# A change to a kernel

A Trainium2 kernel in raw Bass. Each change is traced through the code before it is run; then its result is given, and at the end why.

## The inputs

From the reference program:

~~~python
D_MODEL = 1024
BATCH = 1
SEQ = 512
DEPTH = 2
CHUNK = 64
GLA_HEADS = 4
GLA_DK = 64
GLA_DV = 128
GLA_GATE_RANK = 16
GLA_TAU = 16.0
SB_HEADS = 8
SB_DIM = 64
SB_BLOCK = 128
C_HEADS = 16
C_KV_HEADS = 4
C_DIM = 64
SWA_WINDOW = 128
N_WIN_CHUNKS = SWA_WINDOW // CHUNK
T5_BUCKETS = 32
T5_MAX_DIST = 128
D_FF = 2816
CONV_WIDTH = 3
EPS = 1e-6
AB_SPLITS = [GLA_HEADS * GLA_DK, GLA_HEADS * GLA_DK, GLA_HEADS * GLA_DV,
             GLA_HEADS * GLA_DV, GLA_GATE_RANK,
             SB_HEADS * SB_DIM, SB_HEADS * SB_DIM, SB_HEADS * SB_DIM]
AB_IN = sum(AB_SPLITS)
AB_OUT_IN = GLA_HEADS * GLA_DV + SB_HEADS * SB_DIM
C_SPLITS = [C_HEADS * C_DIM, C_KV_HEADS * C_DIM, C_KV_HEADS * C_DIM]
C_IN = sum(C_SPLITS)
kernel_name = "hybrid_gla_stickbreak_swa_convffn"
_drawn_inputs = setup_inputs
def setup_inputs(seed: int = 0) -> dict:
    key = jax.random.key(seed)
    ks = jax.random.split(key, 20)
    n_even = (DEPTH + 1) // 2
    n_odd = DEPTH // 2
    f32 = jnp.float32
    def w(k, shape, fan_in):
        return jax.random.normal(k, shape, f32) * fan_in ** -0.5
    def gain(k, shape):
        return 1.0 + 0.05 * jax.random.normal(k, shape, f32)
    return {
        "x": jax.random.normal(ks[0], (BATCH, SEQ, D_MODEL), f32),
        "norm_mix": gain(ks[1], (DEPTH, D_MODEL)),
        "norm_ffn": gain(ks[2], (DEPTH, D_MODEL)),
        "norm_final": gain(ks[3], (D_MODEL,)),
        "ab_w_in": w(ks[4], (n_even, D_MODEL, AB_IN), D_MODEL),
        "ab_w_gate2": w(ks[5], (n_even, GLA_GATE_RANK, GLA_HEADS * GLA_DK), GLA_GATE_RANK),
        "ab_b_gate": 0.1 * jax.random.normal(ks[6], (n_even, GLA_HEADS * GLA_DK), f32),
        "ab_gla_norm": gain(ks[7], (n_even, GLA_HEADS * GLA_DV)),
        "ab_w_out": w(ks[8], (n_even, AB_OUT_IN, D_MODEL), AB_OUT_IN),
        "c_w_qkv": w(ks[9], (n_odd, D_MODEL, C_IN), D_MODEL),
        "c_sinks": 0.5 * jax.random.normal(ks[10], (n_odd, C_HEADS), f32),
        "c_w_out": w(ks[11], (n_odd, C_HEADS * C_DIM, D_MODEL), C_HEADS * C_DIM),
        "rel_bias": 0.5 * jax.random.normal(ks[12], (T5_BUCKETS, C_HEADS), f32),
        "ffn_w_up": w(ks[13], (DEPTH, D_MODEL, 2 * D_FF), D_MODEL),
        "ffn_conv_w": w(ks[14], (DEPTH, CONV_WIDTH, 2 * D_FF), CONV_WIDTH),
        "ffn_conv_b": 0.01 * jax.random.normal(ks[15], (DEPTH, 2 * D_FF), f32),
        "ffn_w_down": w(ks[16], (DEPTH, D_FF, D_MODEL), D_FF),
    }
def setup_inputs(seed=0):
    import zlib
    import numpy as np
    out = dict(_drawn_inputs(seed))
    spreads = {}
    factors = {'ab_b_gate': 2.734, 'c_sinks': 8.0, 'ffn_conv_b': 5.589}
    for name, (base, spread) in spreads.items():
        noise = np.random.default_rng([zlib.crc32(name.encode()), seed]).standard_normal(out[name].shape)
        drawn = base * np.exp(spread * noise) if base else spread * noise
        out[name] = __import__('jax').numpy.asarray(drawn.astype(out[name].dtype))
    for name, factor in factors.items():
        out[name] = (out[name] * factor).astype(out[name].dtype)
    return out
~~~

## The kernel

This version passes the check below. Parts that the changes do not touch are left out, as marked.

~~~python
from contextlib import ExitStack
import numpy as np
import concourse.bass as bass
from concourse import mybir
F32 = mybir.dt.float32
F32R = mybir.dt.float32r
BF16 = mybir.dt.bfloat16
ACT = mybir.ActivationFunctionType
ALU = mybir.AluOpType
AX = mybir.AxisListType
P = 128
T = 512
D = 1024
KC = D // P
TT = T // P
LAYERS = 2
CHUNK = 64
NCH = T // CHUNK
# ... lines 19 to 22 left out
CH, CKV, CD = 16, 4, 64
# ... lines 24 to 27 left out
RAW = 4
SPL = 2
UC = KC * P
MIX0 = ([("qb", 0), ("kb", 0)] + [("vb", i) for i in range(4)]
        + [("qb", 1), ("kb", 1), ("kg", 0), ("kg", 1), ("kg", 2), ("qb", 2), ("kb", 2), ("qb", 3)]
# ... lines 33 to 39 stand in the diff
DN = (6, 6, 5, 5)
DOFF = (0, 6, 12, 17)
U_OUT0 = N0
U_UP0 = U_OUT0 + KC
U_DN0 = U_UP0 + UP
U_MIX1 = U_DN0 + 4 * KC
U_OUT1 = U_MIX1 + N1
U_UP1 = U_OUT1 + KC
U_DN1 = U_UP1 + UP
U_END = U_DN1 + 4 * KC
def parts_of(units):
    return [("unit", u, (q, q + 1)) for u in units for q in range(8)]
def joined(seq):
    out = []
    for step in seq:
        if out and step[0] == "unit" == out[-1][0] and step[1] == out[-1][1]:
            out[-1] = ("unit", step[1], (out[-1][2][0], step[2][1]))
        else:
            out.append(step)
    return out
# ... lines 60 to 66 left out
def mix0_order():
    def unit(name, i=0):
        return parts_of([MIX0.index((name, i))])
    def ev(name, i=0):
        return [(name, i, None)]
    def cut(name, i, *steps):
        parts, at = [], 0
        for q, step in zip(steps[::2], steps[1::2]):
            parts += unit(name, i)[at:q] + ev(step)
# ... lines 76 to 78 left out
    seq = q[:4] + k[:4] + ev("sq", 0) + q[4:] + ev("sq", 1) + k[4:]
    seq += unit("vb", 0) + ev("ssq") + cut("vb", 1, 6, "rinv")
    seq += cut("vb", 2, 4, "z", 6, "z_exp") + ev("z_ln") + cut("vb", 3, 4, "z_soft")
    fill = sum((parts_of([u]) for u in range(6, N0)), [])
    for at, name, i in reversed(GLA_AT):
        fill[at:at] = ev(name, i)
    def take(n):
        got = []
        while fill and (n or fill[0][0] != "unit"):
            n -= fill[0][0] == "unit"
            got.append(fill.pop(0))
        return got
    seq += take(SB_PARTS[0][0]) + ev("sfx")
    for h in range(1, SH):
        before, to_exp, to_ln, to_soft, to_sfx = SB_PARTS[h]
        pair_before = ev("pv", h // 2 - 1) if h % 2 == 0 else []
        seq += take(before) + ev("z", h) + pair_before + take(to_exp) + ev("z_exp", h) + take(to_ln) + ev("z_ln", h)
        seq += take(to_soft) + ev("z_soft", h) + take(to_sfx) + ev("sfx", h)
    seq += take(SB_PARTS[SH][0]) + ev("pv", SH // 2 - 1) + take(len(fill))
    seq = with_splits(seq)
    seq += [("out", 0, (4, 5, 6)), ("out", 1, (4, 5, 6)), ("out", 0, (7,)), ("out", 1, (7,)),
            ("out", 0, (0, 1, 2, 3)), ("out", 1, (0, 1, 2, 3))]
    return joined(seq)
def with_splits(seq):
    out = []
    for step in seq:
        out.append(step)
        if step[0] == "unit" and step[2][1] == 8:
            out.append(("split", step[1], None))
    return out
SW_SPLIT = (4, 4, 4, 4, 4, 4, 4, 4, 4)
SW_PARTS = ((2, 2, 1, 8), (0, 2, 1, 9), (0, 2, 1, 6), (0, 2, 1, 6), (0, 2, 1, 7), (0, 2, 1, 6), (4, 2))
def mix1_order():
    def ev(name, i=0):
        return [(name, i, None)]
    def whole(u):
        return parts_of([u]) + ev("split", u)
    seq = whole(0) + ev("ssq") + whole(1) + parts_of([2])[:3] + ev("rinv") + parts_of([2])[3:]
    fill = []
    for u in range(3, N1):
        fill += parts_of([u])[:SW_SPLIT[u - 3]] + ev("split", u - 1) + parts_of([u])[SW_SPLIT[u - 3]:]
    fill += ev("split", N1 - 1)
    def take(n):
        got = []
        while fill and (n or fill[0][0] != "unit"):
            n -= fill[0][0] == "unit"
            got.append(fill.pop(0))
        return got
    for n in range(6):
# ... lines 128 to 140 stand in the diff
S_SINK = S_CONV + LAYERS * UP * 4
S_END = S_SINK + CH // 2
ZOFF = (0, 512, 1024, 896)
ZW = (512, 384, 256, 128)
ZN = 1280
def trunk(nc, xT, w_mix0, w_mix1, w_up, w_down, small, wg2, bias, out):
    ctx = ExitStack()
    with ctx:
# ... lines 149 to 153 left out
        h_hi = sb("h_hi", [P, KC, T], F32R)
        h_lo = sb("h_lo", [P, KC, T], F32R)
        w_raw = [sb(f"w_raw{r}", [P, UC]) for r in range(RAW)]
        w_hi = [sb(f"w_hi{s}", [P, UC], F32R) for s in range(SPL)]
        w_lo = [sb(f"w_lo{s}", [P, UC], F32R) for s in range(SPL)]
# ... lines 159 to 197 left out
        dec = s0("dec", [P, GH // 2, NCH])
# ... lines 199 to 201 left out
        st = [b[:, 0:2, :].rearrange("p a t -> p (a t)").rearrange("p (c v) -> p c v", c=NCH)
# ... lines 203 to 206 left out
        def s1(name, shape, dt=F32):
            return sb(name, shape, dt, m1)
        q1 = s1("q1", [P, KC // 2, NCH, 2, CHUNK])
        k1 = s1("k1", [P, 2, CHUNK + T])
        v1 = s1("v1", [P, TT, CKV * CD])
        v1s = s1("v1s", [P, TT, CKV * CD])
# ... lines 213 to 219 stand in the diff
        ess = [s1(f"es{k}", [P, NCH]) for k in range(2)]
        den = s1("den", [P, NCH])
        rd = s1("rd", [P, NCH])
# ... lines 223 to 228 stand in the diff
        us = [sb(f"us{k}", [P, 2 + T]) for k in range(2)]
        cv = [sb(f"cv{k}", [P, T]) for k in range(4)]
        ps = ctx.enter_context(nc.psum_tensor("ps", [P, 8, T], F32))
        zs = ps[:, 4:7, :].rearrange("p b t -> p (b t)")
        B_O = 7
        B_RES = 4
# ... lines 235 to 238 left out
        B_SC, B_T, B_PV = 2, 4, 6
        w_loaded = [sem(f"w_loaded{r}") for r in range(RAW)]
        w_hi_ready = sem("w_hi_ready")
        w_lo_ready = sem("w_lo_ready")
        unit_done = sem("unit_done")
# ... lines 244 to 261 left out
        a_taken = sem("a_taken")
# ... lines 263 to 302 left out
        c_bias = sem("c_bias")
# ... lines 304 to 335 left out
        def a_before(units, u):
            return sum(n not in B_PARTS for n, _ in units[:u])
        def a_bank0(a):
            return B_Z + a if a < 2 else a % 2
# ... lines 340 to 345 stand in the diff
        def v_tile(tt, n_cols):
            return ps[:, B_PV + tt // 2, (tt % 2) * n_cols:(tt % 2 + 1) * n_cols]
        def b_before(units, u):
            return TT * sum(n in B_PARTS and i == B_PARTS[n] - 1 for n, i in units[:u])
        def b_order(a):
            return (a % 2, 1 - a % 2, 2, 3)
        A_MIX0, B_MIX0 = a_before(MIX0, N0), b_before(MIX0, N0)
# ... lines 353 to 373 left out
        def _(sp):
            def unit(u, r, src, cols=UC):
                sp.wait_ge(w_lo_ready, u - (RAW - 1))
                sp.dma_start(w_raw[r][:, 0:cols], src).then_inc(w_loaded[r], 16)
            def one(t, i):
                return t[bass.ds(i, 1)].rearrange("o p c -> (o p) c")
            for u in range(RAW):
                sp.dma_start(w_raw[u][:, :], w_mix0[u]).then_inc(w_loaded[u], 16)
# ... lines 382 to 385 left out
            with sp.Fori(1, U_UP0 // RAW) as i:
# ... lines 387 to 411 left out
        def _(pool):
# ... lines 413 to 422 left out
            step(g.affine_select(out=ident[:, :], in_=ident[:, :], compare_op=ALU.not_equal, fill=1.0,
# ... lines 424 to 426 left out
            step(g.affine_select(out=negmask[:, :], in_=negmask[:, :], compare_op=ALU.is_ge, fill=0.0,
                                 base=0, pattern=[[-1, P]], channel_multiplier=1))
            step(g.memset(tri_f[:, :], -1.0))
            step(g.affine_select(out=tri_f[:, :], in_=tri_f[:, :], compare_op=ALU.is_ge, fill=0.0,
                                 base=0, pattern=[[-1, P]], channel_multiplier=1))
            step(g.memset(tri16[:, :], 1.0 / TAU))
            step(g.affine_select(out=tri16[:, :], in_=tri16[:, :], compare_op=ALU.is_gt, fill=0.0,
# ... lines 434 to 442 left out
            for half in range(2):
                cols = slice(2 * half, 2 * half + 2)
                pool.wait_ge(var_ready, 2 * LAYERS + half + 1)
                g.tensor_tensor(rinv_col[:, cols], var_col[:, cols], mhalf[:, cols], ALU.pow).then_inc(rcol_ready, 1)
        @block.scalar
        def _(act):
            s = nc.scalar
            def hi(u, gen, r, cols=UC):
# ... lines 451 to 459 stand in the diff
                if not last:
                    s.activation(blk(h_hi, c), blk(x, c), ACT.Copy, scale=gain_at(norm, c)).then_inc(hi_ready, 1)
                s.activation(sq[:, :], blk(x, c), ACT.Square).then_inc(sq_ready, 1)
            def rinv_copy(norm):
                act.wait_ge(rbc_done, norm + 1)
                s.activation(rinv[:, :], ps[:, B_RINV, :], ACT.Copy).then_inc(rinv_ready, 1)
# ... lines 466 to 468 left out
            for c in range(KC):
                if c % 4 == 0:
                    act.wait_ge(w_loaded[c // 4], 16)
                    s.activation(w_hi[c // 4][:, :], w_raw[c // 4][:, :], ACT.Copy).then_inc(w_hi_ready, 1)
# ... lines 473 to 476 left out
                s.activation(h_hi[:, c, :], x[:, c, :], ACT.Copy, scale=gain_at(0, c)).then_inc(hi_ready, 1)
            def b_evac(dst, n_cols, src, tiles):
                for tt in tiles:
                    s.activation(dst[:, tt, :], src(tt, n_cols), ACT.Copy,
                                 scale=rinv_col[:, tt:tt + 1]).then_inc(b_taken, 1)
            for name, i, span in SEQ0:
                if name == "unit":
                    n, part = MIX0[i]
                    if n in B_PARTS and part == B_PARTS[n] - 1:
                        dst, order = {"vb": vb, "va": va, "kg": kg}[n], b_order(a_before(MIX0, i))
                        if span[0] < 4 <= span[1]:
                            act.wait_ge(b_half, b_before(MIX0, i + 1) // TT)
                            b_evac(dst, B_COLS[n], b_tile, order[0:2])
                        if span[1] == 8:
                            act.wait_ge(unit_done, i + 1)
                            b_evac(dst, B_COLS[n], b_tile, order[2:4])
                elif name == "split":
                    hi_static(i + SPL)
# ... lines 495 to 513 left out
                elif name == "pv":
                    act.wait_ge(sb_pv, i + 1)
                    s.activation(oc_hi[:, GH + i, :], ps[:, B_O, :], ACT.Copy).then_inc(oc_hi_ready, 1)
# ... lines 517 to 526 left out
                elif name == "gd":
                    act.wait_ge(g_total, 1)
                    s.activation(dec[:, :, :].rearrange("p a c -> p (a c)"), ps[:, B_G, 0:2 * NCH], ACT.Exp).then_inc(g_exp, 1)
                elif name == "go":
                    act.wait_ge(g_o, i + 1)
                    s.activation(oF[:, 2 * i:2 * i + 2, :].rearrange("p a t -> p (a t)"), g_banks, ACT.Copy).then_inc(g_ocopy, 1)
# ... lines 533 to 539 left out
                elif name == "silu":
                    act.wait_ge(a_taken, a_before(MIX0, MIX0.index(("ra", 2 * i + 1))) + 1)
                    s.activation(raT[:, 2 * i:2 * i + 2, :], raT[:, 2 * i:2 * i + 2, :], ACT.Silu).then_inc(silu_done, 1)
                elif name == "gout":
# ... lines 544 to 552 stand in the diff
                s.activation(gelu_warm[:, :], par[:, 0:1], ACT.Gelu_apprx_tanh).then_inc(warmed, 1)
                def up_hi(i, k, cols=UC):
                    hi(u_up + k + SPL + 4 * i, (u_up + k + SPL) // RAW + i, (u_up + k + SPL) % RAW, cols)
                def mid(i, k):
# ... lines 557 to 567 left out
                def y_hi_part(i, k):
                    act.wait_ge(y_mul, layer * FC + k // 2 + 2 * i + 1)
                    s.activation(blk(y_hi, k // 2 + 2 * i), cv[(k + 1) % 4][:, :], ACT.Copy).then_inc(yhi_ready, 1)
# ... lines 571 to 590 left out
                for k in range(4):
                    up_hi(UP // 4 - 1, k, UC if k < 4 - SPL else DN[k - 4 + SPL] * P)
                    mid(UP // 4 - 1, k)
                    later_stages(UP // 4 - 1, k)
                def down_hi(i, kk, cols):
                    hi(u_dn + kk + SPL + 8 * i, (u_dn + kk + SPL) // RAW + 2 * i, (u_dn + kk + SPL) % RAW, cols)
                for k in range(4, 4 + DRAIN):
                    if k == 3 + DRAIN:
                        down_hi(0, 0, DN[SPL] * P)
                    later_stages(UP // 4 - 1, k)
                def last_hi(k):
                    u = u_dn + 4 * (KC - 1) + k
                    act.wait_ge(w_loaded[u % RAW], 16 * (u // RAW) + 16)
                    act.wait_ge(unit_done, u_dn)
                    s.activation(last_w(h_hi, k), w_raw[u % RAW][:, 0:DN[k] * P], ACT.Copy).then_inc(w_hi_ready, 1)
                def last_squares():
                    for half in range(2):
                        act.wait_ge(x_updated, r0 + KC + half)
# ... lines 609 to 611 left out
                def down_pair(i, final):
                    for kk in range(1, 9):
                        if last and final and 4 <= kk + SPL < 8:
                            last_hi(kk + SPL - 4)
                        elif not final or kk + SPL < 8:
                            down_hi(i, kk, DN[(kk + SPL) % 4] * P)
                        elif next_cols is not None and kk < 8:
                            down_hi(i, kk, next_cols[kk + SPL - 8])
                        if last and final and kk == 7:
                            last_squares()
                        elif kk in (3, 7):
                            norm_tile(norm + 1, kk // 4 + 2 * i, r0 + kk // 4 + 2 * i, last)
# ... lines 624 to 634 stand in the diff
                    if MIX1[i] == ("v", 1):
                        act.wait_ge(unit_done, U_MIX1 + i + 1)
                        b_evac(v1, CKV * CD, v_tile, b_order(0))
                        act.wait_ge(b_taken, B_MIX0 + TT)
# ... lines 639 to 642 left out
                elif name == "s_exp":
# ... lines 644 to 652 left out
                    for c in range(NCH):
# ... lines 654 to 656 left out
                elif name == "t":
                    act.wait_ge(c_t, i + 1)
                    s.activation(prTs[i][:, :, :].rearrange("p c k -> p (c k)"),
                                 ps[:, B_T:B_T + 2, :].rearrange("p b t -> p (b t)"), ACT.Copy).then_inc(c_tc, 1)
# ... lines 661 to 667 stand in the diff
            v = nc.vector
            def lo(u, r, cols=UC):
# ... lines 670 to 677 stand in the diff
                v.tensor_tensor(ssq[:, :], ssq[:, :], squares, ALU.add).then_inc(ssq_added, 1)
            def h_lo_part(norm, c):
                dve.wait_ge(hi_ready, norm * KC + 1 + c)
                v.scalar_tensor_tensor(blk(h_lo, c), blk(x, c), gain_at(norm, c),
                                       blk(h_hi, c).bitcast(F32), ALU.mult, ALU.subtract).then_inc(lo_ready, 1)
            def res_add(c, bank, units):
                dve.wait_ge(unit_done, units)
                v.tensor_tensor(blk(x, c), ps[:, bank, :], blk(x, c), ALU.add).then_inc(x_updated, 1)
            def res_split(norm, c, r, last=False):
                if not last:
# ... lines 688 to 700 left out
            for c in range(KC):
                if c % 4 == 0:
                    lo_static(c // 4)
# ... lines 704 to 708 left out
            def a_evac0(u):
                (n, i), a = MIX0[u], a_before(MIX0, u)
                dve.wait_ge(unit_done, u + 1)
                src = ps[:, a_bank0(a), :]
# ... lines 713 to 718 left out
                ins.then_inc(a_taken, 1)
            for name, i, span in SEQ0:
# ... lines 721 to 734 left out
                elif name == "z_soft":
# ... lines 736 to 741 left out
                    v.tensor_tensor(sbL[:, :], sbS[:, :], sbH[:, :].bitcast(F32), ALU.subtract).then_inc(sb_lo, 1)
                elif name == "pv":
                    dve.wait_ge(oc_hi_ready, i + 1)
                    v.tensor_tensor(oc_lo[:, GH + i, :], ps[:, B_O, :],
                                    oc_hi[:, GH + i, :].bitcast(F32), ALU.subtract).then_inc(oc_lo_ready, 1)
# ... lines 747 to 749 left out
                elif name == "gz_v":
                    dve.wait_ge(g_ln, 1)
                    v.scalar_tensor_tensor(gL[:, :], g_banks, 0.0, gE[:, :], ALU.min, ALU.subtract).then_inc(g_log, 1)
# ... lines 753 to 756 left out
                elif name == "gkv_v":
                    dve.wait_ge(g_kv, i + 1)
                    dve.wait_ge(g_exp, 2)
                    for c in range(NCH):
# ... lines 761 to 763 left out
                        else:
                            dve.wait_ge(g_state, NCH * i + c)
# ... lines 766 to 775 left out
                elif name == "gout":
# ... lines 777 to 779 left out
                        v.scalar_tensor_tensor(oF[:, h, :], oF[:, h, :], par[:, S_GLA + h:S_GLA + h + 1],
                                               raT[:, h, :], ALU.mult, ALU.mult).then_inc(g_out, 1)
                    for h in (2 * i, 2 * i + 1):
# ... lines 783 to 792 stand in the diff
                    lo(u_up + k + SPL + 4 * i, (u_up + k + SPL) % RAW, cols)
                def up_scale(i, k):
                    dve.wait_ge(unit_done, u_up + k + 1 + 4 * i)
# ... lines 796 to 812 left out
                def y_lo_part(i, k):
                    dve.wait_ge(yhi_ready, layer * FC + k // 2 + 2 * i + 1)
                    p = k // 2 + 2 * i
                    v.tensor_tensor(blk(y_lo, p), cv[(k + 1) % 4][:, :], blk(y_hi, p).bitcast(F32),
                                    ALU.subtract).then_inc(ylo_ready, 1)
# ... lines 818 to 844 left out
                for k in range(4):
                    up_scale(UP // 4 - 1, k)
                    up_lo(UP // 4 - 1, k, UC if k < 4 - SPL else DN[k - 4 + SPL] * P)
                    later_stages(UP // 4 - 1, k)
                def down_lo(i, kk, cols):
                    lo(u_dn + kk + SPL + 8 * i, (u_dn + kk + SPL) % RAW, cols)
                for k in range(4, 4 + DRAIN):
                    if k == 3 + DRAIN:
                        down_lo(0, 0, DN[SPL] * P)
                    later_stages(UP // 4 - 1, k)
                def last_lo(k):
                    u = u_dn + 4 * (KC - 1) + k
                    dve.wait_ge(w_hi_ready, u + 1)
                    v.tensor_tensor(last_w(h_lo, k), w_raw[u % RAW][:, 0:DN[k] * P],
                                    last_w(h_hi, k).bitcast(F32), ALU.subtract).then_inc(w_lo_ready, 1)
                def down_pair(i, final):
                    for kk in range(1, 9):
                        j = kk // 4
                        tail = last and final and kk == 7
                        if kk in (3, 7) and not tail:
                            res_add(j + 2 * i, B_RES + j, u_dn + kk + 1 + 8 * i)
                        if last and final and 4 <= kk + SPL < 8:
                            last_lo(kk + SPL - 4)
                        elif not final or kk + SPL < 8:
                            down_lo(i, kk, DN[(kk + SPL) % 4] * P)
                        elif next_cols is not None and kk < 8:
                            down_lo(i, kk, next_cols[kk + SPL - 8])
                        if kk in (3, 7) and not tail:
                            res_split(norm + 1, j + 2 * i, r0 + j + 2 * i, last)
# ... lines 874 to 881 stand in the diff
                src, scale = ps[:, a_bank1(a_before(MIX1, i)), :], rinv[:, :]
                if n == "k":
                    ins = v.tensor_tensor(k1[:, part, CHUNK:CHUNK + T], src, scale, ALU.mult)
# ... lines 885 to 888 left out
                ins.then_inc(a_taken, 1)
            for name, i, span in SEQ1:
                if name == "unit" and span[1] == 8:
# ... lines 892 to 898 stand in the diff
                    v.memset(v1s[0:CHUNK, 0, :], 0.0).then_inc(c_pad, 1)
                    v.tensor_scalar(negsink[:, :], par[:, S_SINK:S_SINK + CH // 2], -1.0, None,
                                    ALU.mult).then_inc(c_sink, 1)
# ... lines 902 to 905 left out
                elif name == "s":
# ... lines 907 to 913 left out
                    v.tensor_tensor(sc[:, :, :].rearrange("p (h c) k -> p h c k", h=2),
                                    ps[:, B_SC:B_SC + 2, :].rearrange("p b (c k) -> p b c k", k=P),
                                    bias_sb[:, 2 * g:2 * g + 2, :].unsqueeze(2).broadcast_to([P, 2, NCH // 2, P]),
                                    ALU.add).then_inc(c_bias, 1)
                    dve.wait_ge(c_bias, i + 1)
# ... lines 919 to 925 left out
                    v.scalar_tensor_tensor(by_head(nm[:, :]), by_head(mx[:, :]), -1.0,
                                           negsink[:, 2 * g:2 * g + 2].unsqueeze(2).broadcast_to([P, 2, NCH // 2]),
                                           ALU.mult, ALU.min).then_inc(c_nm, 1)
                elif name == "s_norm":
# ... lines 930 to 935 left out
                    v.tensor_tensor(pr[:, :, :], pr[:, :, :], rd[:, :].unsqueeze(2).broadcast_to([P, NCH, P]),
                                    ALU.mult).then_inc(c_p, 1)
                elif name == "o":
                    g, b = i // 2, i % 2
# ... lines 940 to 946 stand in the diff
                for c in range(c0, c1):
                    v.scalar_tensor_tensor(x[:, c, tok_half(half)], x[:, c, tok_half(half)], gain_at(2 * LAYERS, c),
                                           ps[:, B_RBC[half], 0:TH], ALU.mult, ALU.mult).then_inc(out_ready, 1)
            for half in range(2):
                toks, cols = tok_half(half), slice(2 * half, 2 * half + 2)
# ... lines 952 to 960 left out
                v.tensor_scalar(var_col[:, cols], ps[:, B_SSQ, cols], 1.0 / D, EPS, ALU.mult, ALU.add).then_inc(var_ready, 1)
# ... lines 962 to 964 left out
                v.tensor_tensor(diag[:, toks].rearrange("p (a t) -> p a t", a=2),
                                ident[:, :].unsqueeze(1).broadcast_to([P, 2, P]),
                                rinv_col[:, cols].unsqueeze(2).broadcast_to([P, 2, P]), ALU.mult).then_inc(diag_ready, 1)
                last_scale(half, 0, KC if half else EARLY)
        @block.tensor
        def _(pe):
            mm = nc.tensor.matmul
            def three(dst, w, m, first, last, shared=False):
# ... lines 973 to 987 stand in the diff
            def b_unit(u, part, parts, tile, n_cols, span=(0, 8), a_taken_by=None):
                low_first = tile is b_tile and part == parts - 1
                if span[0] == 0:
                    pe.wait_ge(w_lo_ready, u + 1)
                blocks = -(-KC // parts)
                steps = (min(KC, (part + 1) * blocks) - part * blocks) * TT
                for step in range(span[0] * steps // 8, span[1] * steps // 8):
                    half, rest = divmod(step, steps // 2)
                    k, tt = rest // 2, (1 if low_first else 3) - 2 * (half - 2 * low_first * half) - rest % 2
                    c = part * blocks + k
# ... lines 998 to 1004 stand in the diff
                if span[1] == 8:
                    ins.then_inc(unit_done, 1)
            def ssq_mm(norm):
# ... lines 1008 to 1010 left out
                for tt in range(TT):
                    ins = mm(ps[:, B_SSQ, tt:tt + 1], ssq[:, tt * P:(tt + 1) * P], ones[:, 0:1],
# ... lines 1013 to 1016 left out
                mm(ps[:, B_RINV, :], ones[:, :], diag[:, :], start=True, stop=True).then_inc(rbc_done, 1)
            def out_blocks(units, u0, c, blocks, first, last, o_hi, o_lo, ready):
                if first:
# ... lines 1020 to 1032 stand in the diff
                return all(step[:2] != seq[at][:2] for step in seq[:at])
            def is_last(seq, at):
                return all(step[:2] != seq[at][:2] for step in seq[at + 1:])
# ... lines 1036 to 1048 stand in the diff
                def down_pair(i, first):
                    for j in range(2):
                        if not (first and r0 == 0):
                            pe.wait_ge(x_updated, r0 + j - 1 + 2 * i)
                        for k in range(4):
                            kk = u_dn + 4 * j + k
                            pe.wait_ge(w_lo_ready, kk + 1 + 8 * i)
                            if first and j == 0:
# ... lines 1057 to 1063 stand in the diff
                with pe.Fori(1, KC // 2 - (1 if last else 0)) as i:
                    down_pair(i, False)
                if last:
                    down_tail(u_dn, r0)
            def down_tail(u_dn, r0):
                pe.wait_ge(x_updated, r0 + KC - 3)
                for k in range(4):
                    u = u_dn + 4 * (KC - 2) + k
# ... lines 1072 to 1078 stand in the diff
                for half in range(2):
                    toks = tok_half(half)
                    for k in range(4):
                        if half == 0:
                            pe.wait_ge(w_lo_ready, u_dn + 4 * (KC - 1) + k + 1)
                        for b in range(DN[k]):
# ... lines 1085 to 1089 left out
                            w = tuple(last_w(t, k)[:, b * P:(b + 1) * P] for t in (h_hi, h_lo))
                            ins = three(ps[:, B_LAST[half], 0:TH], w, (y_hi[:, c, toks], y_lo[:, c, toks]),
# ... lines 1092 to 1095 left out
            def last_sum(half):
                pe.wait_ge(ssq_added, NADD * 2 * LAYERS + KC + half + 1)
                for tt in (2 * half, 2 * half + 1):
                    ins = mm(ps[:, B_SSQ, tt:tt + 1], ssq[:, tt * P:(tt + 1) * P], ones[:, 0:1], start=True, stop=True)
# ... lines 1100 to 1107 left out
            for at, (name, i, span) in enumerate(SEQ0):
                if name == "unit":
                    n, part = MIX0[i]
                    a, b_done = a_before(MIX0, i), b_before(MIX0, i)
                    if n in B_PARTS:
                        if part == 0 and span[0] == 0:
# ... lines 1114 to 1117 left out
                        b_unit(i, part, B_PARTS[n], b_tile, B_COLS[n], span,
                               a if a > 2 else None)
                    else:
                        if a >= 4 and span[0] == 0:
                            pe.wait_ge(a_taken, a - 1)
# ... lines 1123 to 1129 stand in the diff
                    rinv_mm(0)
                elif name == "z":
                    j, rows = i // 2, slice(SD * (i % 2), SD * (i % 2) + SD)
                    pe.wait_ge(a_taken, a_before(MIX0, MIX0.index(("kb", j))) + 1)
# ... lines 1134 to 1142 left out
                elif name == "sfx":
                    pe.wait_ge(sb_lo, i + 1)
                    for b in range(TT):
                        for c in range(b, TT):
                            lhs = negtri if c == b else negones
                            dst = zs[:, ZOFF[b] + (c - b) * P:ZOFF[b] + ZW[b]]
                            for part in (sbH, sbL):
                                ins = mm(dst, lhs[:, :], part[:, ZOFF[c]:ZOFF[c] + ZW[c]],
                                         start=False, stop=c == TT - 1 and part is sbL, skip_group_check=True)
# ... lines 1152 to 1161 left out
                elif name == "gt":
                    pe.wait_ge(b_taken, b_before(MIX0, MIX0.index(("kg", 2)) + 1))
                    for tt in range(TT):
                        ins = nc.tensor.transpose(ps[0:RANK, B_G, tt * P:(tt + 1) * P], kg[:, tt, GH * GK:KG],
# ... lines 1166 to 1188 left out
                elif name == "gkv":
                    pe.wait_ge(g_kd, 1)
                    pe.wait_ge(b_taken, B_MIX0)
                    if i:
                        pe.wait_ge(g_state, NCH * i)
                    for h in (2 * i, 2 * i + 1):
                        for c in range(NCH):
                            tok = slice(CHUNK * (c % 2), CHUNK * (c % 2) + CHUNK)
                            ins = mm(ps[GK * (h % 2):GK * (h % 2) + GK, B_G + c % 2, (c // 2) * GV:(c // 2 + 1) * GV],
                                     kg[tok, c // 2, h * GK:(h + 1) * GK], va[tok, c // 2, h * GV:(h + 1) * GV],
                                     start=True, stop=True)
                    ins.then_inc(g_kv, 1)
                elif name == "go":
                    pe.wait_ge(a_taken, a_before(MIX0, MIX0.index(("qa", 1))) + 1)
                    pe.wait_ge(g_state, 2 * NCH)
                    if i:
                        pe.wait_ge(g_ocopy, i)
                    for c in range(NCH):
# ... lines 1207 to 1219 left out
                elif name == "out":
                    if is_first(SEQ0, at):
                        pe.wait_ge(a_taken, A_MIX0 - 1 + i)
                    def ready(k):
                        pe.wait_ge(*((gla_lo_ready, k + 1) if k < GH else (oc_lo_ready, k - GH + 1)))
                    out_blocks(MIX0, U_OUT0, i, span, is_first(SEQ0, at), is_last(SEQ0, at), oc_hi, oc_lo, ready)
            out_tiles(MIX0, U_OUT0, 0, oc_hi, oc_lo)
            ffn(0, 1, U_UP0, U_DN0, KC, False)
            for at, (name, i, span) in enumerate(SEQ1):
                if name == "unit":
                    n, part = MIX1[i]
                    a = a_before(MIX1, i)
                    if n == "v":
                        b_unit(U_MIX1 + i, part, B_PARTS[n], v_tile, CKV * CD, span)
# ... lines 1234 to 1240 stand in the diff
                    rinv_mm(2)
                elif name == "s":
                    g, half = i // 2, i % 2
                    for unit in (("k", g // 2), ("q", 2 * g + 1)):
                        pe.wait_ge(a_taken, A_MIX0 + a_before(MIX1, MIX1.index(unit)) + 1)
                    pe.wait_ge(c_pad, 1)
                    pe.wait_ge(c_bias, i)
                    for c in range(4 * half, 4 * half + 4):
                        for hh in range(2):
                            rows = slice(CD * hh, CD * hh + CD)
                            ins = mm(ps[:, B_SC + hh, (c % 4) * P:(c % 4 + 1) * P],
# ... lines 1252 to 1254 left out
                elif name == "t":
                    if i == 0:
                        pe.wait_ge(a_taken, A_MIX0 + 4)
                    pe.wait_ge(c_p, i + 1)
                    pe.wait_ge(c_tc, i)
                    for c in range(NCH):
# ... lines 1261 to 1263 left out
                elif name == "o":
# ... lines 1265 to 1272 left out
                    for c in range(4 * half, 4 * half + 4):
                        vals = v1 if c % 2 else v1s
                        for hh in range(2):
                            kv = 2 * (g // 2) + hh
                            ins = mm(ps[CD * hh:CD * hh + CD, B_PV + half, (c % 4) * P:(c % 4 + 1) * P],
                                     vals[:, c // 2, kv * CD:(kv + 1) * CD], prTs[i][:, 4 * hh + c % 4, :],
                                     start=True, stop=True)
# ... lines 1280 to 1286 stand in the diff
            out_tiles(MIX1, U_OUT1, 2 * KC, o1_hi, o1_lo)
            ffn(1, 3, U_UP1, U_DN1, 3 * KC, True)
def t5_bucket(rel):
    buckets, far = 32, 128
# ... lines 1291 to 1298 left out
def moving(w):
    k, n = w.shape
    per = UC // n
    parts = -(-k // (P * per))
    w = np.concatenate([w, np.zeros((parts * per * P - k, n), w.dtype)])
    units = w.reshape(parts, per, P, n).transpose(0, 2, 1, 3).reshape(parts, P, per * n)
    return np.concatenate([units, np.zeros((parts, P, UC - per * n), w.dtype)], axis=2)
# ... lines 1306 to 1308 left out
def kernel(x, norm_mix, norm_ffn, norm_final, ab_w_in, ab_w_gate2, ab_b_gate, ab_gla_norm, ab_w_out,
# ... lines 1310 to 1321 left out
    w_mix0 = np.concatenate([np.stack([parts[n][i] for n, i in MIX0]), stationary(w_out0[0])])
    q_heads = [h for a in range(4) for h in (a, 4 + a)] + [h for a in range(4) for h in (8 + a, 12 + a)]
    wq, wk, wv = np.split(w_qkv[0], [CH * CD, CH * CD + CKV * CD], axis=1)
    wq = wq.reshape(D, CH, CD)[:, q_heads].reshape(D, CH * CD)
    parts = {"q": stationary(wq), "k": stationary(wk), "v": moving(wv)}
    wo = w_out1[0].reshape(CH, CD, D)[q_heads].reshape(CH * CD, D)
# ... lines 1328 to 1355 left out
~~~

## The check

Each version is built for the chip and then run in the instruction-level simulator with its race detector on. The run must end, and the outputs must be finite and agree with the reference within bounds. A version can fail by a data race, a semaphore race, a deadlock, NaN or inf, wrong values, a read of memory that it has not written, or a refusal by the build. The simulator fills memory that was never written with NaN and refuses most reads of bytes that still belong to an earlier tile.

## Change 1, to the kernel above

~~~diff
--- before.py
+++ after.py
@@ -33,7 +33,7 @@
         + [("va", i) for i in range(4)] + [("kb", 3), ("qa", 0), ("qa", 1)] + [("ra", i) for i in range(4)])
 KG = GH * GK + RANK
 N0 = len(MIX0)
-MIX1 = [("k", 0), ("q", 0), ("q", 1), ("k", 1)] + [("q", i) for i in range(2, 7)] + [("v", 0), ("v", 1), ("q", 7)]
+MIX1 = [("k", 0), ("q", 0), ("q", 1), ("k", 1)] + [("q", i) for i in range(2, 6)] + [("v", 0), ("v", 1), ("q", 6), ("q", 7)]
 N1 = len(MIX1)
 UP = 2 * FC
 DRAIN = 3
@@ -128,13 +128,19 @@
         before, to_t, to_exp, to_norm = SW_PARTS[n]
         seq += take(before) + ev("s", n) + take(to_t) + (ev("t", n - 1) if n else []) + take(to_exp) + ev("s_exp", n)
         seq += take(to_norm) + ev("s_norm", n)
-    seq += take(SW_PARTS[6][0]) + ev("t", 5) + take(SW_PARTS[6][1]) + ev("o", 0) + ev("o", 1) + take(len(fill))
-    seq += ev("o", 2) + ev("s", 6) + ev("o", 3) + ev("s_exp", 6) + ev("s", 7)
-    seq += [("out", 0, (0, 1)), ("out", 1, (0, 1))] + ev("s_norm", 6) + ev("o", 4) + ev("o", 5) + ev("s_exp", 7)
-    seq += [("out", 0, (2, 3))] + ev("t", 6) + [("out", 0, (4, 5))] + ev("s_norm", 7) + ev("o", 6) + ev("t", 7)
-    seq += [("out", 1, (2, 3))] + ev("o", 7) + [("out", 1, (4, 5))]
-    return joined(seq + [("out", 0, (6, 7)), ("out", 1, (6, 7))])
+    seq += take(SW_PARTS[6][0]) + ev("t", 5) + ev("o", 0) + take(SW_PARTS[6][1]) + ev("o", 1) + ev("o", 2)
+    seq += take(len(fill)) + ev("o", 3) + ev("s", 6) + ev("o", 4) + ev("o", 5) + ev("s", 7) + ev("s_exp", 6)
+    seq += [("out", 0, (0, 1, 2, 3, 4, 5))] + ev("s_norm", 6) + ev("s_exp", 7) + [("out", 1, (0, 1, 2, 3))]
+    seq += ev("t", 6) + [("out", 1, (4, 5))] + ev("s_norm", 7) + ev("o", 6) + [("out", 2, (0, 1))]
+    seq += ev("t", 7) + [("out", 2, (2, 3))] + ev("o", 7) + [("out", 2, (4, 5))]
+    return joined(seq + [("out", 0, (6, 7)), ("out", 1, (6, 7)), ("out", 2, (6, 7))])
 SEQ0, SEQ1 = mix0_order(), mix1_order()
+SPL1 = 3
+def slot(u):
+    return ((U_MIX1 + 1) % 2, U_MIX1 % 2, 2)[(u - U_MIX1 - 1) % 3] if U_MIX1 <= u < U_UP1 else u % SPL
+def slot_free(u):
+    last = [k for k in range(u) if slot(k) == slot(u)]
+    return max(last[-1] + 1 if last else 0, U_UP0 if slot(u) >= SPL else 0)
 S_GAIN = 0
 S_GLA = S_GAIN + 5 * KC
 S_CONV = S_GLA + GH
@@ -213,7 +219,8 @@
         bias_sb = s1("bias_sb", [P, CH // 2, P])
         scs = [s1(f"sc{k}", [P, NCH, P]) for k in range(2)]
         prs = [s1(f"pr{k}", [P, NCH, P]) for k in range(2)]
-        prTs = [s1(f"prT{n}", [P, NCH, P]) for n in range(CH // 2)]
+        prTs = [s1(f"prT{n}", [P, NCH, P]) for n in range(CH // 2 - 2)]
+        prTs += prTs[0:2]
         mx = s1("mx", [P, NCH])
         nms = [s1(f"nm{k}", [P, NCH]) for k in range(2)]
         rss = [s1(f"rs{k}", [P, NCH]) for k in range(2)]
@@ -223,6 +230,8 @@
         negsink = s1("negsink", [P, CH // 2])
         o1_hi = s1("o1_hi", [P, KC, T], F32R)
         o1_lo = s1("o1_lo", [P, KC, T], F32R)
+        w_hi.append(s1("w_hi2", [P, UC], F32R))
+        w_lo.append(s1("w_lo2", [P, UC], F32R))
         m1.close()
         y_hi = sb("y_hi", [P, FC, T], F32R)
         y_lo = sb("y_lo", [P, FC, T], F32R)
@@ -340,6 +349,8 @@
         def a_bank1(a):
             return a % 2 + (B_T if a in (2, 3) else 0)
         def out_bank(c, units):
+            if units is MIX1 and c in (2, 3):
+                return B_SC + c - 2
             return (a_before(units, len(units)) + c) % 2 if c < 2 else B_RES + c % 2
         def b_tile(tt, n_cols):
             return ps[:, tt, 0:n_cols]
@@ -451,9 +462,11 @@
                 act.wait_ge(w_loaded[r], 16 * gen + 16)
                 act.wait_ge(unit_done, u - (SPL - 1))
                 s.activation(w_hi[r % SPL][:, 0:cols], w_raw[r][:, 0:cols], ACT.Copy).then_inc(w_hi_ready, 1)
-            def hi_static(u, cols=UC):
-                if u < U_END:
-                    hi(u, u // RAW, u % RAW, cols)
+            def hi_static(u):
+                r, n = u % RAW, slot(u)
+                act.wait_ge(w_loaded[r], 16 * (u // RAW) + 16)
+                act.wait_ge(unit_done, slot_free(u))
+                s.activation(w_hi[n][:, :], w_raw[r][:, :], ACT.Copy).then_inc(w_hi_ready, 1)
             def norm_tile(norm, c, r, last=False):
                 act.wait_ge(x_updated, r + 1)
                 act.wait_ge(ssq_added, norm * NADD + 1 + c)
@@ -544,9 +557,10 @@
                     for h in (2 * i, 2 * i + 1):
                         act.wait_ge(g_out, h + 1)
                         s.activation(oc_hi[:, h, :], oF[:, h, :], ACT.Copy).then_inc(gla_hi_ready, 1)
-            def w_out(norm, u0, r0):
+            def w_out(norm, u0, r0, ahead):
                 for c in range(KC):
-                    hi_static(u0 + c + SPL)
+                    if c + ahead < KC + SPL:
+                        hi_static(u0 + c + ahead)
                     norm_tile(norm, c, r0 + c)
             def ffn(layer, norm, u_up, u_dn, r0, next_cols, last):
                 act.wait_ge(warmed, layer)
@@ -624,11 +638,12 @@
                 with act.Fori(0, KC // 2 - 1) as i:
                     down_pair(i, False)
                 down_pair(KC // 2 - 1, True)
-            w_out(1, U_OUT0, 0)
+            w_out(1, U_OUT0, 0, SPL)
             ffn(0, 1, U_UP0, U_DN0, KC, [UC] * SPL, False)
+            hi_static(U_MIX1 + SPL)
             for name, i, span in SEQ1:
                 if name == "split":
-                    hi_static(U_MIX1 + i + SPL)
+                    hi_static(U_MIX1 + i + SPL1)
                 elif name == "unit" and span[1] == 8:
                     if i == 0:
                         act.dma_start(bias_sb[:, :, :], bias.rearrange("p (n k) -> p n k", k=P)).then_inc(bias_loaded, 16)
@@ -661,7 +676,7 @@
                 elif name == "o":
                     act.wait_ge(c_pv, i + 1)
                     s.activation(o1_half(o1_hi, i // 2, i % 2), o1_psum(i % 2), ACT.Copy).then_inc(o1_hi_ready, 1)
-            w_out(3, U_OUT1, 2 * KC)
+            w_out(3, U_OUT1, 2 * KC, SPL1)
             ffn(1, 3, U_UP1, U_DN1, 3 * KC, None, True)
         @block.vector
         def _(dve):
@@ -670,8 +685,10 @@
                 dve.wait_ge(w_hi_ready, u + 1)
                 v.tensor_tensor(w_lo[r % SPL][:, 0:cols], w_raw[r][:, 0:cols],
                                 w_hi[r % SPL][:, 0:cols].bitcast(F32), ALU.subtract).then_inc(w_lo_ready, 1)
-            def lo_static(u, cols=UC):
-                lo(u, u % RAW, cols)
+            def lo_static(u):
+                dve.wait_ge(w_hi_ready, u + 1)
+                v.tensor_tensor(w_lo[slot(u)][:, :], w_raw[u % RAW][:, :], w_hi[slot(u)][:, :].bitcast(F32),
+                                ALU.subtract).then_inc(w_lo_ready, 1)
             def add_sq(norm, c, squares=sq[:, :]):
                 dve.wait_ge(sq_ready, norm * KC + 1 + c)
                 dve.wait_ge(ssq_added, norm * NADD + 1 + c)
@@ -783,10 +800,11 @@
                         dve.wait_ge(gla_hi_ready, h + 1)
                         v.tensor_tensor(oc_lo[:, h, :], oF[:, h, :], oc_hi[:, h, :].bitcast(F32),
                                         ALU.subtract).then_inc(gla_lo_ready, 1)
-            def w_out(norm, u0, r0, units):
+            def w_out(norm, u0, r0, units, ahead):
                 for c in range(KC):
                     res_add(c, out_bank(c, units), u0 + c + 1)
-                    lo_static(u0 + c + SPL)
+                    if c + ahead < KC + SPL:
+                        lo_static(u0 + c + ahead)
                     res_split(norm, c, r0 + c)
             def ffn(layer, norm, u_up, u_dn, r0, next_cols, last):
                 def up_lo(i, k, cols=UC):
@@ -874,8 +892,9 @@
                 with dve.Fori(0, KC // 2 - 1) as i:
                     down_pair(i, False)
                 down_pair(KC // 2 - 1, True)
-            w_out(1, U_OUT0, 0, MIX0)
+            w_out(1, U_OUT0, 0, MIX0, SPL)
             ffn(0, 1, U_UP0, U_DN0, KC, [UC] * SPL, False)
+            lo_static(U_MIX1 + SPL)
             def a_evac1(i):
                 n, part = MIX1[i]
                 dve.wait_ge(unit_done, U_MIX1 + i + 1)
@@ -892,7 +911,7 @@
                     if i >= 2 and MIX1[i][0] not in B_PARTS:
                         a_evac1(i)
                 elif name == "split":
-                    lo_static(U_MIX1 + i + SPL)
+                    lo_static(U_MIX1 + i + SPL1)
                 elif name == "ssq":
                     rms(2)
                     v.memset(k1[:, :, 0:CHUNK], 0.0).then_inc(c_pad, 1)
@@ -940,7 +959,7 @@
                     dve.wait_ge(o1_hi_ready, i + 1)
                     v.tensor_tensor(o1_half(o1_lo, g, b), o1_psum(b), o1_half(o1_hi, g, b).bitcast(F32),
                                     ALU.subtract).then_inc(o1_lo_ready, 1)
-            w_out(3, U_OUT1, 2 * KC, MIX1)
+            w_out(3, U_OUT1, 2 * KC, MIX1, SPL1)
             ffn(1, 3, U_UP1, U_DN1, 3 * KC, None, True)
             def last_scale(half, c0, c1):
                 dve.wait_ge(rbc_done, 2 * LAYERS + half + 1)
@@ -973,15 +992,15 @@
                 mm(dst, w[0], m[0], start=first, stop=False, skip_group_check=shared)
                 mm(dst, w[0], m[1], start=False, stop=False, skip_group_check=shared)
                 return mm(dst, w[1], m[0], start=False, stop=last, skip_group_check=shared)
-            def w_blocks(r, c, n=P):
-                return tuple(t[r % SPL][:, c * n:(c + 1) * n] for t in (w_hi, w_lo))
-            def a_unit(u, r, bank, h_blocks=None, span=(0, KC)):
+            def w_blocks(s, c, n=P):
+                return tuple(t[s][:, c * n:(c + 1) * n] for t in (w_hi, w_lo))
+            def a_unit(u, s, bank, h_blocks=None, span=(0, KC)):
                 if span[0] == 0:
                     pe.wait_ge(w_lo_ready, u + 1)
                 for c in range(*span):
                     if h_blocks is not None:
                         pe.wait_ge(lo_ready, h_blocks + c + 1)
-                    ins = three(ps[:, bank, :], w_blocks(r, c), (h_hi[:, c, :], h_lo[:, c, :]),
+                    ins = three(ps[:, bank, :], w_blocks(s, c), (h_hi[:, c, :], h_lo[:, c, :]),
                                 c == 0, c == KC - 1)
                 if span[1] == KC:
                     ins.then_inc(unit_done, 1)
@@ -998,7 +1017,7 @@
                     if a_taken_by is not None and c == 0 and tt == 1:
                         pe.wait_ge(a_taken, a_taken_by)
                     tok = slice(tt * P, (tt + 1) * P)
-                    ins = three(tile(tt, n_cols), (h_hi[:, c, tok], h_lo[:, c, tok]), w_blocks(u % RAW, k, n_cols),
+                    ins = three(tile(tt, n_cols), (h_hi[:, c, tok], h_lo[:, c, tok]), w_blocks(slot(u), k, n_cols),
                                 c == 0 and (tile is b_tile or tt % 2 == 1), c == KC - 1, tile is v_tile)
                     if low_first and step == steps // 2 - 1:
                         ins.then_inc(b_half, 1)
@@ -1020,13 +1039,13 @@
                     pe.wait_ge(w_lo_ready, u0 + c + 1)
                 for k in blocks:
                     ready(k)
-                    ins = three(ps[:, out_bank(c, units), :], w_blocks((u0 + c) % RAW, k),
+                    ins = three(ps[:, out_bank(c, units), :], w_blocks(slot(u0 + c), k),
                                 (o_hi[:, k, :], o_lo[:, k, :]), first and k == blocks[0], last and k == blocks[-1])
                 if last:
                     ins.then_inc(unit_done, 1)
             def out_tiles(units, u0, r0, o_hi, o_lo):
-                for c in range(2, KC):
-                    if c >= 4:
+                for c in range(3 if units is MIX1 else 2, KC):
+                    if c >= (6 if units is MIX1 else 4):
                         pe.wait_ge(x_updated, r0 + c - 1)
                     out_blocks(units, u0, c, range(KC), True, True, o_hi, o_lo, lambda k: None)
             def is_first(seq, at):
@@ -1036,13 +1055,13 @@
             def ffn(layer, norm, u_up, u_dn, r0, last):
                 def up(i, k):
                     pe.wait_ge(u_scaled, layer * UP + k - 3 + 4 * i)
-                    a_unit(u_up + k + 4 * i, u_up + k, k)
-                a_unit(u_up, u_up, 0, norm * KC)
+                    a_unit(u_up + k + 4 * i, (u_up + k) % SPL, k)
+                a_unit(u_up, slot(u_up), 0, norm * KC)
                 ssq_mm(norm)
-                a_unit(u_up + 1, u_up + 1, 1)
+                a_unit(u_up + 1, slot(u_up + 1), 1)
                 rinv_mm(norm)
-                a_unit(u_up + 2, u_up + 2, 2)
-                a_unit(u_up + 3, u_up + 3, 3)
+                a_unit(u_up + 2, slot(u_up + 2), 2)
+                a_unit(u_up + 3, slot(u_up + 3), 3)
                 with pe.Fori(1, UP // 4) as i:
                     for k in range(4):
                         up(i, k)
@@ -1057,7 +1076,7 @@
                                 pe.wait_ge(ylo_ready, layer * FC + DOFF[k] + DN[k])
                             for b in range(DN[k]):
                                 c = DOFF[k] + b
-                                ins = three(ps[:, B_RES + j, :], w_blocks(kk, b),
+                                ins = three(ps[:, B_RES + j, :], w_blocks(kk % SPL, b),
                                             (y_hi[:, c, :], y_lo[:, c, :]), c == 0, c == FC - 1)
                             ins.then_inc(unit_done, 1)
                 down_pair(0, True)
@@ -1072,7 +1091,7 @@
                     pe.wait_ge(w_lo_ready, u + 1)
                     for b in range(DN[k]):
                         c = DOFF[k] + b
-                        ins = three(ps[:, B_RES, :], w_blocks(u % RAW, b), (y_hi[:, c, :], y_lo[:, c, :]),
+                        ins = three(ps[:, B_RES, :], w_blocks(slot(u), b), (y_hi[:, c, :], y_lo[:, c, :]),
                                     c == 0, c == FC - 1)
                     ins.then_inc(unit_done, 1)
                 pe.wait_ge(u_scaled, LAYERS * UP)
@@ -1123,7 +1142,7 @@
                         if b_done and span[0] == 0:
                             after_group = MIX0[i - 1][0] in B_PARTS
                             pe.wait_ge(b_taken, b_done - TT + 1 if after_group else b_done)
-                        a_unit(i, i, a_bank0(a), 0 if i < 2 else None, span)
+                        a_unit(i, slot(i), a_bank0(a), 0 if i < 2 else None, span)
                 elif name == "ssq":
                     ssq_mm(0)
                 elif name == "rinv":
@@ -1234,7 +1253,7 @@
                     else:
                         if a >= 4 and span[0] == 0:
                             pe.wait_ge(a_taken, A_MIX0 + a - 1)
-                        a_unit(U_MIX1 + i, U_MIX1 + i, a_bank1(a), 2 * KC if i == 0 else None, span)
+                        a_unit(U_MIX1 + i, slot(U_MIX1 + i), a_bank1(a), 2 * KC if i == 0 else None, span)
                 elif name == "ssq":
                     ssq_mm(2)
                 elif name == "rinv":
@@ -1280,7 +1299,10 @@
                     ins.then_inc(c_pv, 1)
                 elif name == "out":
                     if is_first(SEQ1, at):
-                        pe.wait_ge(a_taken, A_MIX0 + a_before(MIX1, N1) - 1 + i)
+                        if i < 2:
+                            pe.wait_ge(a_taken, A_MIX0 + a_before(MIX1, N1) - 1 + i)
+                        else:
+                            pe.wait_ge(c_bias, CH // 2)
                     def ready(k):
                         pe.wait_ge(o1_lo_ready, 2 * (k // 2) + 2)
                     out_blocks(MIX1, U_OUT1, i, span, is_first(SEQ1, at), is_last(SEQ1, at), o1_hi, o1_lo, ready)
~~~

### Trace

**Step 1, the hunks in order.**
- MIX1: `("v", 0), ("v", 1)` move ahead of `("q", 6)`. N1 stays 4+4+2+2 = 12.
- mix1_order: the tail is re-ordered, and `("out", 2, ...)` steps join it.
- New `SPL1 = 3`, `slot`, `slot_free`.
- prTs: six tensors, with entries 6 and 7 aliasing 0 and 1.
- m1: `w_hi2` and `w_lo2` are appended as w_hi[2] and w_lo[2].
- out_bank: c = 2, 3 of MIX1 use banks B_SC, B_SC+1.
- ACT: hi_static uses slot and slot_free; w_out gains `ahead`; an extra `hi_static(U_MIX1 + SPL)`; splits run SPL1 ahead.
- DVE: the same for lo_static, but without slot_free.
- PE: w_blocks takes a slot; callers pass slot(u) or `% SPL`; out_tiles starts at 3 for MIX1; "out" 2 waits on c_bias.

**Step 2, unit numbers.** MIX0 has 2+4+8+4+3+4 = 25 entries. D_FF/128 = 22, so UP = 44. U_OUT0 = 25, U_UP0 = 33, U_DN0 = 77, U_MIX1 = 109, U_OUT1 = 121, U_UP1 = 129.

**Step 3, the schedule.** The fill holds units 3..11, 72 parts. The six SW_PARTS rows take 13+12+9+9+10+9 = 62, then 4 more makes 66 before `ev("o", 0)`. The v units are fill parts 40 to 55, so both are issued before the first "o". The "s" 6 step needs q7, which is complete after `take(len(fill))`. No step is placed ahead of its operand here.

**Step 4, prTs aliasing.** Could "t" 6 overwrite prTs[0] before "o" 0 reads it? ACT writes it after `act.wait_ge(c_t, i + 1)`. The PE issues "t" 6 after "o" 0, and the Trainium skill's TensorE page says MATMULs start and complete in program order. The same holds for 7 and "o" 1. That is closed.

**Step 5, the out banks.** a_before(MIX1, 12) = 10, so out 0 and 1 use banks 0 and 1. Out 2 uses bank 2, which the scores also use; `pe.wait_ge(c_bias, CH // 2)` waits for 8, the last evacuation of scores. Out 0 with blocks 0..5 waits for o1_lo_ready of 6, which "o" 0..5 supply. out_tiles at c = 3 uses bank 3, later in PE order, so the same wait covers it.

**Step 6, space.** Two prT tensors of 4096 bytes go, and w_hi2 and w_lo2 of 4096 each come. The m1 sum is unchanged.

**Step 7, the slot table.** `((U_MIX1 + 1) % 2, U_MIX1 % 2, 2)[(u - U_MIX1 - 1) % 3]` is (0, 1, 2). Values:
- u = 109: (-1) % 3 = 2, slot 2.
- u = 110: 0, slot 0.
- u = 111: 1, slot 1.
- u = 112: 2, slot 2.
- u = 113: slot 0.
- u = 126, 127, 128: slots 1, 2, 0.

Who splits unit 109? ACT does it in the final layer-0 down_pair, with `down_hi(i, kk, next_cols[kk + SPL - 8])`. At i = 3, kk = 6 the unit is 77+6+2+24 = 109 and r = 85 % 4 = 1. The writer is `s.activation(w_hi[r % SPL][:, 0:cols], ...)`, that is w_hi[1]. DVE's `lo` writes w_lo[1] in the same way. At kk = 7, unit 110 goes to w_hi[0], which matches slot(110).

**Step 8, the reader of unit 109.** PE runs `a_unit(U_MIX1 + i, slot(U_MIX1 + i), a_bank1(a), ...)` with i = 0, so s = 2. It waits `w_lo_ready` of 110, which the lo of unit 109 supplies, and reads `t[s]` for t in (w_hi, w_lo): w_hi2 and w_lo2. Does another write reach those first? The writers of slot 2 are hi_static and lo_static with slot(u) = 2. hi_static(111), issued first, has slot 1. The next is split 0: `hi_static(U_MIX1 + i + SPL1)` = 112, slot 2. slot_free(112) finds last[-1] = 109, so ACT waits for unit_done of 110, which is unit 109 finished. Hence the first write of slot 2 comes strictly after the PE read. The mismatch does not depend on the parity of U_MIX1, because index -1 % 3 is always 2 and `r % SPL` is never 2.

**Step 9, what lies there.** Before w_hi2, m1 holds 16384 + 4608 + 8192 + 4096 + 16384 + 24576 + 320 + 32768 = 107328 bytes. y_hi and y_lo take 90112, us 4112, cv 8192: 102416 from the same base, if the stack restarts there. So w_hi2 lies past those, over layer-0 mixing tensors or over bytes never written. The allocation lines of those tensors are left out. Either way the bytes are not those of a weight split.

**Step 10, does unit 111 disturb anything first?** It writes w_hi[1], where the split of 109 sits unread by the PE. slot_free(111) = 108, since the last slot-1 unit below 111 is 107. DVE's lo(109) reads w_hi[1]. DVE then issues res_add at kk = 7, whose x_updated ACT awaits in norm_tile before hi_static(111). The Trainium skill calls the VectorE queue strict FIFO, so this write comes after that read in practice.

**Step 11, the end of the chain.** w_out with ahead 3 runs c = 0..6, units 124..130. Unit 129 takes slot 1 and waits for 127; unit 130 takes slot 0 and waits for unit_done of 129. PE at c = 7 needs w_lo_ready of 129, from c = 4, and x_updated up to c = 5. Neither needs unit 130, so there is no cycle. Splits cover 112..123 and the extra call covers 111, so the counts match.

**Step 12, weighing.** The certain fault is in `slot`: unit 109 is split into slot 1 and multiplied from slot 2, before any write under w_hi2 or w_lo2. It is met on every schedule at the first matmul of layer 1's mixing. The simulator should report it as a read of unwritten memory or of an earlier tensor's bytes. If the read were let through, NaN or wrong k values would follow. The forecast is a refused or uninitialised read.

Verdict before the run: it reads memory that it has not written, or goes out of bounds (chance of passing: 3 in 100).

### Result

The version read memory that it had not written, or went out of bounds.

~~~text
RuntimeError: Attempt to read data for sbuf tensor w_hi2 (id: 81) accessed memory that's potentially conflicting with
  - oc_lo (line 156, 
~~~

## Trying a fix

Steps 7 and 8 already found this fault. The message names `w_hi2`, the slot 2 tensor from which the PE multiplies unit 109, while `down_hi` split that unit into `w_hi[1]`. It also names `oc_lo` of layer 0 as the conflicting tensor; the text is cut after "line 156".

~~~diff
--- before.py
+++ after.py
@@ -138,5 +138,5 @@
 SPL1 = 3
 def slot(u):
-    return ((U_MIX1 + 1) % 2, U_MIX1 % 2, 2)[(u - U_MIX1 - 1) % 3] if U_MIX1 <= u < U_UP1 else u % SPL
+    return ((U_MIX1 + 1) % 2, U_MIX1 % 2, 2)[(u - U_MIX1 - 1) % 3] if U_MIX1 < u < U_UP1 else u % SPL
 def slot_free(u):
     last = [k for k in range(u) if slot(k) == slot(u)]
~~~

Unit 109 now takes 109 % 2 = 1, the slot its split fills; 110, 111, 112 keep 0, 1, 2. `slot_free(111)` becomes 110, so ACT waits for unit 109, whose inputs ACT and DVE have already issued: no cycle. Slot 2 is first written for unit 112, after layer 0's feed-forward. Units 121 to 123 hold distinct slots. The risk left is a fault in the re-ordered tail, or in omitted waits, that the first read hid. Chance of passing: 86 in 100.

The patched version passed the check.

The pass confirms that the one changed line removes the refused read, and that units 109 to 112 in slots 1, 0, 1, 2 run clean in the simulator; the patched version was not run on a chip. The patch cures the fault. Unit 111 is split only after unit 109 is finished, since both use slot 1; the kernel before the change had the same wait, `unit_done` of 110. From unit 112 on the three slots rotate as the change set out.

## Why change 1 failed

The rule that decides the case comes from the code: a unit must be multiplied from the slot into which it was split. The last layer-0 `down_pair` splits unit 109 with `r % SPL`. Before the change the PE read it with `w_hi` and `w_lo` indexed by `r % SPL` too, so writer and reader agreed by construction.

A chip would be harmed too (not run): old bytes would serve as weights, giving wrong k values.

The trace in hindsight. The forecast was right, and by the real cause. Step 8 decided it, on the slot table of step 7.

Step 9 rested on left-out allocation lines and left two outcomes open, an earlier tensor or never-written bytes. The message settles it: `oc_lo`, an earlier tensor. Steps 4 and 5 close places that the patched version keeps, and so does step 11: unit 129 still takes slot 1 and waits for `unit_done` of 127. The patched version passed the simulator with them, and the chip is not run. Step 10's `slot_free(111)` = 108 holds for the failing version; in the patched version it is 110.

To carry over. When a change replaces a fixed buffer rotation by a slot function for part of a sequence, evaluate that function on the first units of the part and compare with the slot that the unchanged code before it wrote. Here the preloaded units 109 and 110 must keep slots 1 and 0.
